# A change to a kernel

A Trainium2 kernel in raw Bass. Each change is traced through the code before it is run; then its result is given, and at the end why.

## The inputs

From the reference program:

~~~python
D_MODEL = 2048
BATCH = 1
SEQ = 512
DEPTH = 1
DEC_BATCH = 8
DEC_SEQ = 4
PAST_LEN = 4096
PAGE_SIZE = 128
D_MIX = D_MODEL
D_GLA = D_MIX // 2
GLA_HEADS = 4
GLA_DK = D_GLA // 2 // GLA_HEADS
GLA_DV = D_GLA // GLA_HEADS
GLA_RANK = 16
GLA_TAU = 16.0
GLA_CHUNK = 64
D_CONV = D_MIX // 4
CONV_W = 3
D_CM = D_MIX // 4
CM_HEADS = 4
CM_HD = D_CM // CM_HEADS
CM_CHUNK = 128
D_FF = ((8 * D_MODEL + 3 * 256 - 1) // (3 * 256)) * 256
EPS = 1e-6
IN_SIZES = (GLA_HEADS * GLA_DK, GLA_HEADS * GLA_DK, D_GLA, D_GLA, GLA_RANK,
            D_CONV, D_CONV, D_CONV, D_CM, D_CM)
D_IN = sum(IN_SIZES)
kernel_name = "hybrid_gla_shortconv_chunkmlp_step"
_drawn_inputs = setup_inputs
def setup_inputs(seed: int = 0) -> dict:
    key = jax.random.key(seed)
    ks = jax.random.split(key, 24)
    nrm = lambda k, s: jax.random.normal(k, s, dtype=jnp.float32)
    return {
        "x_prompt": nrm(ks[0], (BATCH, SEQ, D_MODEL)),
        "x_sample": nrm(ks[1], (DEC_BATCH, DEC_SEQ, D_MODEL)),
        "state_gla": nrm(ks[2], (DEPTH, DEC_BATCH, GLA_HEADS, GLA_DK, GLA_DV)),
        "state_conv": nrm(ks[3], (DEPTH, DEC_BATCH, CONV_W - 1, D_CONV)),
        "norm1_g": 1.0 + 0.05 * nrm(ks[4], (DEPTH, D_MODEL)),
        "w_in": nrm(ks[5], (DEPTH, D_MODEL, D_IN)) * D_MODEL ** -0.5,
        "w_a2": nrm(ks[6], (DEPTH, GLA_RANK, GLA_HEADS * GLA_DK)) * GLA_RANK ** -0.5,
        "b_a": 0.1 * nrm(ks[7], (DEPTH, GLA_HEADS * GLA_DK)),
        "gla_g": 1.0 + 0.05 * nrm(ks[8], (DEPTH, D_GLA)),
        "conv_w": nrm(ks[9], (DEPTH, CONV_W, D_CONV)) * CONV_W ** -0.5,
        "conv_b": 0.01 * nrm(ks[10], (DEPTH, D_CONV)),
        "cm_ln_g": 1.0 + 0.05 * nrm(ks[11], (DEPTH, D_CM)),
        "cm_ln_b": 0.01 * nrm(ks[12], (DEPTH, D_CM)),
        "cm_ws": 0.1 * nrm(ks[13], (DEPTH, CM_HEADS, CM_CHUNK, CM_CHUNK)),
        "cm_bs": 1.0 + 0.1 * nrm(ks[14], (DEPTH, CM_HEADS, CM_CHUNK)),
        "w_out": nrm(ks[15], (DEPTH, D_MIX, D_MODEL)) * D_MIX ** -0.5,
        "norm2_g": 1.0 + 0.05 * nrm(ks[16], (DEPTH, D_MODEL)),
        "w_gate": nrm(ks[17], (DEPTH, D_MODEL, D_FF)) * D_MODEL ** -0.5,
        "w_up": nrm(ks[18], (DEPTH, D_MODEL, D_FF)) * D_MODEL ** -0.5,
        "w_down": nrm(ks[19], (DEPTH, D_FF, D_MODEL)) * D_FF ** -0.5,
        "final_g": 1.0 + 0.05 * nrm(ks[20], (D_MODEL,)),
    }
def setup_inputs(seed=0):
    import zlib
    import numpy as np
    out = dict(_drawn_inputs(seed))
    spreads = {}
    factors = {'gla_g': 3.239, 'conv_b': 8.0, 'cm_ln_b': 5.759, 'cm_bs': 3.194, 'norm2_g': 2.826}
    for name, (base, spread) in spreads.items():
        noise = np.random.default_rng([zlib.crc32(name.encode()), seed]).standard_normal(out[name].shape)
        drawn = base * np.exp(spread * noise) if base else spread * noise
        out[name] = __import__('jax').numpy.asarray(drawn.astype(out[name].dtype))
    for name, factor in factors.items():
        out[name] = (out[name] * factor).astype(out[name].dtype)
    return out
~~~

## The kernel

This version passes the check below. Parts that the changes do not touch are left out, as marked.

~~~python
from contextlib import ExitStack
import concourse.bass as bass
from concourse import mybir
F32 = mybir.dt.float32
F32R = mybir.dt.float32r
I32 = mybir.dt.int32
ALU = mybir.AluOpType
ACT = mybir.ActivationFunctionType
P = 128
D = 2048
KT = D // P
TP = 512
DB, DS = 8, 4
TS = DB * DS
T = TP + TS
QB = P + DS
TH = T // 2
# ... lines 18 to 23 left out
FT = DFF // P
# ... lines 25 to 45 left out
BATCHES = KT // 4
C_B = C_OUT + NP * BATCHES
C_ST = C_B + KT
NS = FT + NCH * BATCHES
HID_FORM = (0, 3, 6, 1, 4, 2, 5)
TAIL = NS - BATCHES
C11, C22, C12, C21 = range(4)
PARTS = ((0, 1), (1, 1), (0, 0), (1, 0))
HELD = TAIL - 1
# ... lines 55 to 77 left out
def mixer_plan():
# ... lines 79 to 84 left out
    order = [piece for c in sorted(plan) for piece in plan[c]]
# ... lines 86 to 94 left out
def build(nc, xT, w_alr, w_in, w_kv, w_kc, w_oa, w_out, w_gu, w_d4, w_d3, vecs, wa2, wm, wsbd, bs, s0, cbuf, ident, tri, maskA, maskS,
          bmask, yT, gla_p, gla_s, conv_o, cmv):
    with ExitStack() as ctx:
# ... lines 98 to 104 left out
        rstd = sb("rstd", [P, T])
# ... lines 106 to 193 left out
        acc = [ctx.enter_context(nc.psum_tensor(f"acc{i}", [P, 2, 512], F32)) for i in range(2)]
        g01 = ctx.enter_context(nc.psum_tensor("g01", [P, 2, 512], F32))
        g23 = ctx.enter_context(nc.psum_tensor("g23", [P, 2, 512], F32))
        g = [g01[:, 0, :], g01[:, 1, :], g23[:, 0, :], g23[:, 1, :]]
        w_11, w_21 = w_raw[:, 0, :], w_raw[:, 1, :]
        pa, pb, pc, pd = acc[1], acc[0], g01, g23
# ... lines 200 to 208 left out
        sq4 = [b.rearrange("p (q t) -> p q t", q=2) for b in (tmp[:, 0, :], tmp[:, 1, :], gate, up)]
# ... lines 210 to 313 left out
        c_read = sem("c_read")
# ... lines 315 to 326 left out
        part_sq = sem("part_sq")
        part_add = sem("part_add")
        std_row = sem("std_row")
        factor = sem("factor")
        factor_copy = sem("factor_copy")
        out_v = sem("out_v")
        out_p = sem("out_p")
        stored = sem("stored")
        plan, order = mixer_plan()
        def number(piece):
            return order.index(piece) + 1
        def parts(kinds, piece):
            return sum(p[0] in kinds for p in order[:number(piece)])
        def landed(c, slot):
            skipped = 0 if c < C_Q else NPQ * NQ if c < C_OUT else NPQ * NQ + NP * BATCHES
            return (c - skipped) * 8 - 8 * (slot % RAW)
        def done_q(n):
            return C_Q + n + 1
        def split_q(n):
            return C_Q + n - 1
        def rhs_kv(idx, j):
            if idx in (0, 3, 5):
                k, a = 2 * j + (idx > 0), int(idx == 5)
                return op_hi[:, k, a * TH:(a + 1) * TH], op_lo[:, k, a * TH:(a + 1) * TH]
            b = T_OF[(1, 2, 4, 6).index(idx)]
            return th[:, b, j, :], tl[:, b, j, :]
        def block_kv(idx):
            return (w_11[:, 0:HQ * P], kv_s[:], kv_s[:], kv_12[:], w_11[:, 0:HQ * P], kv_s[:], kv_22[:])[idx]
        def slot_kv(n):
            return (C_Q + n) % RING
        def done(n):
            return C_ST + n + 1
        def split(n):
# ... lines 360 to 365 stand in the diff
            return C_OUT + n + 1
        def split_a(n):
            return C_OUT + n - 1
        def block_a(idx):
            return (w_11, w_s[:], w_s[:], w_12[:], w_11, w_s[:], w_22[:])[idx]
        def rows(b):
            return trunk[:, 4 * b:4 * b + 4, :].rearrange("p (q r) (t c) -> p q r t c", r=2, t=2)
        def pairs_of(s):
            return PAIRS_H[(s - FT) // BATCHES]
        def other_22(s):
            return FT + 3 <= s < TAIL and s % 2
        def home_22(s):
            return tmp[:].rearrange("p a t -> p (a t)")[:, 0:CH] if other_22(s) else w_22[:]
        def wait_22(engine, s):
            others = sum(bool(other_22(i)) for i in range(s + 1))
            if other_22(s):
                engine.wait_ge(blk_22_in, 16 * others)
            else:
                engine.wait_ge(blk_in[2], 16 * (s + 1 - others))
        def block_of(s, idx):
            return (w_11, w_s[:], w_s[:], w_12[:], w_11 if s <= FT else w_t, w_s[:], home_22(s))[idx]
        def product_at(s, pos):
            return LAST_ORDER[pos] if s == NS - 1 else HELD_ORDER[pos] if s == HELD else pos
        def held_block(s, pos):
            return s == NS - 1 and pos in (6, 8)
        def columns(s):
            return CH if s < FT else 2 * pairs_of(s) * P
        block = ctx.enter_context(nc.Block())
        @block.sync
        def _(sp):
# ... lines 396 to 508 left out
            def load_block(s, j):
# ... lines 510 to 525 left out
                elif j == 2 and FT + 3 < s <= TAIL:
# ... lines 527 to 584 left out
            for s in range(FT + 1, NS):
                for j in (1, 3, 0, 2) if s == FT + 1 else (2, 0, 1, 3) if FT + 3 <= s <= TAIL else (0, 1, 3, 2):
# ... lines 587 to 605 left out
            for i, j in enumerate((3, 2)):
                sp.dma_start(w_raw[:, i, :], w_d4[4 * (HELD - FT - 2 * BATCHES) + j]).then_inc(held_in[i], 16)
# ... lines 608 to 618 left out
        def _(pool):
# ... lines 620 to 635 left out
            for i, a in enumerate((1, 0)):
                pool.wait_ge(factor, i + 1)
                pool.wait_ge(y_scaled, KT + 4 * i)
                for k in range(NV_OUT, KT, 2):
                    y = trunk[:, k:k + 2, a * TH:(a + 1) * TH]
                    nc.gpsimd.tensor_tensor(y_out[a][k // HP][:, k % HP:k % HP + 2, :], y, rstd[:, a * TH:(a + 1) * TH].unsqueeze(1).to_broadcast([P, 2, TH]),
                                            ALU.mult).then_inc(out_p, 1)
        @block.scalar
        def _(act):
# ... lines 645 to 712 left out
            def post(kind, i):
                act.wait_ge(inter, number((kind, i)))
                last = None
                if kind == "var1":
                    last = nc.scalar.activation(two(rstd[:]), g01[:, :, 0:TH], ACT.Sqrt, bias=EPS, scale=1.0 / D)
# ... lines 718 to 720 left out
                elif kind == "z":
# ... lines 722 to 726 left out
                    for j in js:
                        last = nc.scalar.activation(loga[0:rows, j, :], loga[0:rows, j, :], ACT.Exp, scale=-1.0)
# ... lines 729 to 733 left out
                elif kind == "b":
                    w = 4 * (P if i < 4 else TS)
                    nc.scalar.activation(ex_p[:, 0:w], g[0][:, 0:w], ACT.Exp).then_inc(a_to_v, 1)
                    nc.scalar.activation(ex_n[:, 0:w], g[0][:, 0:w], ACT.Exp, scale=-1.0).then_inc(a_to_v, 1)
# ... lines 738 to 747 left out
                elif kind == "var_cm":
                    last = nc.scalar.activation(two(lnb[:]), g23[:, :, 0:TH], ACT.Sqrt, bias=EPS, scale=1.0 / (4 * P))
# ... lines 750 to 762 left out
                elif kind == "on":
                    last = nc.scalar.activation(two(orstd), g01[:, :, 0:TH], ACT.Sqrt, bias=EPS, scale=1.0 / DV)
                if last is None:
                    last = act.nop()
# ... lines 767 to 795 left out
            def mix_block_hi(s, idx):
# ... lines 797 to 801 left out
                if idx == 4:
                    act.wait_ge(acc_free, N_IN)
                    if s:
                        act.wait_ge(ca_read, 4 * (s - 1) + C22 + 1)
                    nc.scalar.copy(pb[:, :, 0:TH], pa[:, :, 0:TH]).then_inc(seeded_a, 1)
                if idx == 5:
                    if s:
                        act.wait_ge(ca_read, 4 * (s - 1) + C12 + 1)
                    else:
                        act.wait_ge(mix_done, KT)
                    nc.scalar.copy(aside[:, :, 1, :], pc[:, :, 0:TH]).then_inc(p5_aside, 1)
# ... lines 813 to 819 left out
            def bank_read_kv(s, piece):
                if s >= 2:
                    act.wait_ge(kv_read, 4 * (s - 2) + piece + 1)
            def seed_d_kv(s):
                side = slice(s % 2, s % 2 + 1)
                bank_read_kv(s, C21)
                nc.scalar.copy(pd[:, side, 0:TH], pb[:, side, 0:TH]).then_inc(seeded_d_kv, 1)
            def kv_block_hi(s, pos):
# ... lines 828 to 831 left out
                if pos == 4:
                    if s == 0:
                        act.wait_ge(acc_free, 5)
                    bank_read_kv(s, C22)
                    nc.scalar.copy(pb[:, side, 0:TH], pa[:, side, 0:TH]).then_inc(seeded_kv, 1)
                if pos == 5:
                    bank_read_kv(s, C12)
                    if s == 0:
                        act.wait_ge(sq_add, KT)
                    nc.scalar.copy(aside[:, side, 1, :], pc[:, side, 0:TH]).then_inc(p5_kv, 1)
# ... lines 842 to 873 left out
            for c in range(C_T, C_OUT):
                act.wait_ge(chunk_done, c + 1)
                if c >= C_OUT - 4:
# ... lines 877 to 883 left out
                    continue
# ... lines 885 to 888 left out
                        post(kind, i)
                if c == OSQ_AT:
                    act.wait_ge(post_v, parts(V_KINDS, ("p", PAIRS - 1)))
                    act.wait_ge(post_a, parts(A_KINDS, ("p", PAIRS - 1)))
                    out_squares(0)
                split_hi(c + 4, c + 4)
                if c == MIX_SINGLE_AT:
                    mix_single_hi()
                if c + 2 in QS_AT:
                    split_s0_hi(QS_AT.index(c + 2))
            def square(src, n):
                if n >= 2:
                    act.wait_ge(hsq_add, n if n < KT else n + 1)
                nc.scalar.activation(tmp[:, n % 2, :], src, ACT.Square).then_inc(hsq_done, 1)
            def residual_out(m):
                act.wait_ge(acc_free, N_IN + m + 1)
                nc.scalar.mul(trunk[:, m, :], hst[:, m % 4, :], vec[:, V_G2 + m:V_G2 + m + 1]).then_inc(xg_done, 1)
            def single_hi(i):
                act.wait_ge(xg_done, 2 * i + 2)
                nc.scalar.copy(sg_hi[:, 0, i, :], xg[:, i, 0, :])
                nc.scalar.copy(sg_hi[:, 1:3, i, :], xg[:, i, 2:4, :]).then_inc(sg_h, 1)
            def last_single_hi(i):
                act.wait_ge(xg_done, KT - 1 + i)
                b = slice(0, 1) if i == 0 else slice(1, 3)
                t = slice(0, 1) if i == 0 else slice(2, 4)
                nc.scalar.copy(sg_hi[:, b, T_LAST, :], xg[:, T_LAST, t, :]).then_inc(sg_h, 1)
            def form_t_hi(f, at, end, made):
                act.wait_ge(chunk_done, C_B if f < 2 else C_ST)
                act.wait_ge(t_made, made)
                nc.scalar.copy(opf_hi[:, f, at:end], xg[:, at:end, T_OF[f], :]).then_inc(t_hi, 1)
# ... lines 919 to 925 stand in the diff
                bank_read(s, C21)
                nc.scalar.copy(pd[:, sides(s), 0:TH], pb[:, sides(s), 0:TH]).then_inc(seeded_d, 1)
            def bank_copy(s, idx):
                act.wait_ge(chunk_done, done(at(s) + idx - 4))
                if idx == 1 and s >= 2 and s - 1 != HELD:
                    seed_d(s - 1)
                if idx == 0 and s == 1:
                    act.wait_ge(chunk_done, done(4))
                    seed_d(0)
                if idx == 4:
                    bank_read(s, C22)
                    nc.scalar.copy(pb[:, sides(s), 0:TH], pa[:, sides(s), 0:TH]).then_inc(seeded, 1)
                if idx == 5:
                    if s == 0:
                        act.wait_ge(h_out, 16 * HK)
                    if s > FT:
                        act.wait_ge(summed, s - FT)
                    else:
                        bank_read(s, C12)
                    to_sbuf(up_sb[:, :, 1, :], pc, s, p5_out)
                if idx == 6:
                    to_sbuf(up_sb[:, :, 0, :], pb, s, u2_out)
            def block_hi(s, idx, copied=False):
                n = at(s) + idx
                if not copied:
                    bank_copy(s, idx)
                which = product_at(s, idx)
                src = block_of(s, which)
                if held_block(s, idx):
                    i = (6, 8).index(idx)
# ... lines 956 to 988 left out
            def part_square(i):
# ... lines 990 to 992 left out
                nc.scalar.activation(sq4[i], part_of(i), ACT.Square).then_inc(part_sq, 1)
            def part_gain(i):
                act.wait_ge(part_sq, i + 1)
# ... lines 996 to 999 left out
            def last_square(q):
                act.wait_ge(y_part, 4 + q)
                nc.scalar.activation(sq4[3][:, q, :], part_of(3)[:, q, :], ACT.Square).then_inc(part_sq, 1)
            def last_gain(q):
                act.wait_ge(part_sq, 4 + q)
# ... lines 1005 to 1060 left out
            def std():
                act.wait_ge(var_done, 1)
                for a, t in enumerate((pc, pd)):
                    last = nc.scalar.activation(rstd[:, a * TH:(a + 1) * TH], t[:, 1, 0:TH], ACT.Sqrt, bias=EPS,
                                                scale=1.0 / D)
                last.then_inc(std_done, 1)
            for s in range(1, NS - 1):
                for idx in range(NP if s != HELD else len(HELD_ORDER)):
                    if s == HELD and idx >= 3:
# ... lines 1070 to 1073 left out
                        continue
# ... lines 1075 to 1090 left out
                    if s > TAIL and idx >= 3:
                        finish(4 * (s - 1 - TAIL) + idx - 3)
            def row_std(a, sums, n):
                act.wait_ge(var_done, n)
                nc.scalar.activation(rstd[:, a * TH:(a + 1) * TH], sums, ACT.Sqrt, bias=EPS, scale=1.0 / D)\
                    .then_inc(std_row, 1)
            def copy_factor(a, bank, n):
                act.wait_ge(factor, n)
                nc.scalar.copy(bank, rstd[:, a * TH:(a + 1) * TH]).then_inc(factor_copy, 1)
# ... lines 1100 to 1119 left out
            act.wait_ge(c_read, 4 * NS + 4 + 2)
# ... lines 1121 to 1125 left out
            row_std(1, pc[:, 1, 0:TH], 2)
            copy_factor(1, pc[:, 0, 0:TH], 1)
# ... lines 1128 to 1132 left out
            row_std(0, pa[:, 0, 0:TH], 3)
            copy_factor(0, pa[:, 1, 0:TH], 2)
        @block.tensor
        def _(pe):
# ... lines 1137 to 1197 left out
            def piece(kind, i):
# ... lines 1199 to 1216 left out
                if kind == "var1":
                    pe.wait_ge(zeroed, 4)
                    pe.wait_ge(sq_add, KT)
                    last = ones_product(g01, rstd[:])
# ... lines 1221 to 1316 left out
            banks = (pa, pc, pb, pa, pb, pc, pd)
            def tile_half(c):
                t, half = tile_of(c), c % 2
                chunk(c, c, t, t, range(HK * half, HK * (half + 1)), half == 0, half == 1)
                for kind, i in plan.get(c, ()):
                    piece(kind, i)
            def kv_product(s, pos):
# ... lines 1324 to 1327 left out
                if idx is None:
                    for bank, m, a in ((pa, 0, 0), (pc, 0, 1), (pb, 1, 1), (pd, 1, 0)):
                        if bank is pc:
# ... lines 1331 to 1351 left out
            for s in range(NQ):
                for pos in range(NPQ):
                    if pos == 0 and s < 2:
                        pe.wait_ge(acc_free, 4)
                    elif pos == 0:
                        pe.wait_ge(kv_read, 4 * (s - 2) + C11 + 1)
                    elif pos == 1 and s < 2:
                        pe.wait_ge(post_a, 1)
                    elif pos == 1:
                        pe.wait_ge(kv_read, 4 * (s - 2) + C12 + 1)
# ... lines 1362 to 1386 left out
            for s in range(BATCHES):
                for idx in range(NP):
# ... lines 1389 to 1394 left out
                    elif idx == 0:
                        pe.wait_ge(ca_read, 4 * (s - 1) + C11 + 1)
                    elif idx == 1 and s:
                        pe.wait_ge(ca_read, 4 * (s - 1) + C12 + 1)
# ... lines 1399 to 1406 left out
                    if s == 0 and idx in (1, 2, 4, 6):
                        pe.wait_ge(ta_rdy, (1, 2, 4, 6).index(idx) + 1)
                    mix_product(s, idx)
            pe.wait_ge(op_rdy, KT + HK)
            with pe.Fori(0, KT // 4) as i:
                for s in range(4):
                    pe.wait_ge(ca_read, 4 * (BATCHES - 1) + (C11, C22)[s % 2] + 1)
# ... lines 1414 to 1443 left out
            def quad(c, n, s, first=False, second=False):
                side = (n // NP) % 2
                for idx in range(NP):
                    ready = None
                    if idx == 0:
                        pe.wait_ge(c_read, s * 4 + C11 + 1)
# ... lines 1450 to 1455 left out
                    elif idx == 1 and not first:
                        pe.wait_ge(c_read, s * 4 + C12 + 1)
# ... lines 1458 to 1465 left out
                    if second and idx == 1:
                        pe.wait_ge(std_done, 1)
                    if first and idx == 1:
                        pe.wait_ge(t_rdy, 6)
                    if first and idx == 2:
                        def ready(j):
                            if j == T_LAST:
                                pe.wait_ge(t_rdy, 7)
                    if first and idx in (3, 5):
                        pe.wait_ge(sg_rdy, T_LAST + 2)
                    if first and idx == 4:
                        pe.wait_ge(t_rdy, 8)
                    if first and idx == 6:
                        pe.wait_ge(t_rdy, 9)
                    if first and idx == 0:
                        pe.wait_ge(hi_ready, C_ST - 1)
                        pe.wait_ge(sg_rdy, 1)
                        nc.tensor.matmul(pd[:, 0, 0:TH], w_hi[:, C_ST % RING, 0:P], form_hi[0][:, 0, :], start=True,
                                         stop=True, skip_group_check=True)
                    product(c + idx, n + idx, (side,), HK, ready=ready)
                    if first and idx == NP - 1:
                        pe.wait_ge(hsq_add, KT + 1)
                        for a, t in enumerate((pc, pd)):
                            last = nc.tensor.matmul(t[:, 1, 0:TH], onesf[:], rstd[:, a * TH:(a + 1) * TH],
                                                    start=True, stop=True, skip_group_check=True)
                        last.then_inc(var_done, 1)
            for q in range(4):
                quad(C_ST + NP * q, NP * q, q, first=q == 0, second=q == 1)
            with pe.Fori(1, FT // 4) as i:
                for q in range(4):
# ... lines 1496 to 1504 stand in the diff
                    pe.wait_ge(u2_out, s + 1)
                elif idx == 5:
                    pe.wait_ge(p5_out, s + 1)
                elif idx == 6:
                    pe.wait_ge(seeded_d, seeds_d(s))
            for s in range(FT, NS - 1):
                ch, b = divmod(s - FT, BATCHES)
                for pos, idx in enumerate(HELD_ORDER if s == HELD else range(NP)):
                    down_wait(s, idx)
                    if b == 0:
                        pe.wait_ge(form_in[idx], 32 * (ch + 1))
                    product(C_ST + at(s) + pos, at(s) + pos, (0, 1), PAIRS_H[ch], 4 * (ch % 2), which=idx)
            def square_sums(out, bufs, start=True, stop=True):
                for i, buf in enumerate(bufs):
                    last = nc.tensor.matmul(out, onesf[:], buf, start=start and i == 0,
                                            stop=stop and i == len(bufs) - 1, skip_group_check=True)
                if stop:
                    last.then_inc(var_done, 1)
            n, read = at(NS - 1), 4 * NS + 4
            h, e, e_held = PAIRS_H[NCH - 1], 4 * ((NCH - 1) % 2), 4 * ((NCH - 2) % 2)
            for pos, idx in enumerate(HELD_ORDER + (3,)):
                down_wait(NS - 1, idx)
                product(C_ST + n + pos, n + pos, (0, 1), h, e, which=idx)
            product(C_ST + n + 6, n + 6, (0,), h, e_held, which=3, ends=False)
            pe.wait_ge(c_read, read + 1)
            pe.wait_ge(part_add, 1)
            square_sums(pc[:, 1, 0:TH], (rstd[:, TH:T],))
            product(C_ST + n + 6, n + 6, (1,), h, e_held, which=3)
            down_wait(NS - 1, 6)
            product(C_ST + n + 7, n + 7, (0, 1), h, e, which=6)
# ... lines 1535 to 1542 stand in the diff
        @block.vector
        def _(dve):
            own, took = Count(), Count()
            def chain(ins):
                ins.then_inc(v_own, 1)
                dve.wait_ge(v_own, own.up())
            def take():
                dve.wait_ge(a_to_v, took.up())
            def f32(ap):
                return ap.bitcast(F32)
            def split_lo(c, slot):
                dve.wait_ge(hi_ready, c - 1)
                nc.vector.tensor_tensor(w_lo[:, slot % RING, :], w_raw[:, slot % RAW, :],
                                        f32(w_hi[:, slot % RING, :]), ALU.subtract).then_inc(lo_ready, 1)
            def op_lo_scaled(k, n, gcol):
                dve.wait_ge(op_h, n)
                nc.vector.scalar_tensor_tensor(out=op_lo[:, k, :], in0=trunk[:, k, :], scalar=vec[:, gcol:gcol + 1],
                                               in1=f32(op_hi[:, k, :]), op0=ALU.mult, op1=ALU.subtract)\
                    .then_inc(op_rdy, 1)
            dve.wait_ge(alr_hi, 1)
            nc.vector.tensor_tensor(alw[:, :, RANK:2 * RANK], al_raw.rearrange("p (k m) -> p k m", k=KT),
                                    f32(alw[:, :, 0:RANK]), ALU.subtract).then_inc(alr_w, 1)
            for k in range(KT):
                op_lo_scaled(k, k + 1, V_G1 + k)
                if k == 1:
                    dve.wait_ge(first_hi, 1)
                    nc.vector.tensor_tensor(w_lo[:, 2, 0:CH // 2], w_raw[:, 0, 0:CH // 2], f32(w_hi[:, 2, 0:CH // 2]),
                                            ALU.subtract).then_inc(first_lo, 1)
                    dve.wait_ge(hi_ready, 1)
                    nc.vector.tensor_tensor(w_lo[:, 2, CH // 2:], w_raw[:, 0, CH // 2:], f32(w_hi[:, 2, CH // 2:]),
                                            ALU.subtract).then_inc(lo_ready, 1)
# ... lines 1574 to 1590 left out
            for k in range(KT):
                dve.wait_ge(sq_done, k + 1)
                if k == 0:
                    nc.vector.tensor_copy(rstd[:], tmp[:, 0, :]).then_inc(sq_add, 1)
                else:
                    dve.wait_ge(sq_add, k)
                    nc.vector.tensor_tensor(rstd[:], rstd[:], tmp[:, k % 2, :], ALU.add).then_inc(sq_add, 1)
# ... lines 1598 to 1611 left out
            def normalised(out, src, rows=P):
                nc.vector.tensor_tensor(out, src[0:rows, :, 0:TH], two(rstd[0:rows, :]), ALU.mult)\
# ... lines 1614 to 1657 left out
            def post(kind, i):
                dve.wait_ge(inter, number((kind, i)))
                last = None
                if kind == "var1":
                    dve.wait_ge(post_a, parts(A_KINDS, (kind, i)))
                    chain(nc.vector.reciprocal(rstd[:], rstd[:]))
                    dve.wait_ge(acc_free, 1)
                    last = nc.vector.tensor_tensor(alr, alr, rstd[0:2 * RANK, :], ALU.mult)
# ... lines 1666 to 1827 left out
                if last is None:
                    last = dve.nop()
# ... lines 1830 to 1862 left out
            def evac(t):
                if t < T_CONV:
# ... lines 1865 to 1867 left out
                    dve.nop().then_inc(v_to_a, 1)
# ... lines 1869 to 1884 left out
                else:
# ... lines 1886 to 1889 left out
                    dve.nop().then_inc(v_to_a, 1)
# ... lines 1891 to 1919 left out
            def kv_outputs(s, piece):
                q, y = s % 2, kv[:, s]
                dve.wait_ge(chunk_done, done_q(NPQ * s + (5, 5, 6, 7)[piece]))
                if piece == C11:
                    nc.vector.tensor_tensor(y[:, 0, 0:TH], pa[:, q, 0:TH], rstd[:, 0:TH], ALU.mult).then_inc(kv_read, 1)
                elif piece == C22:
# ... lines 1926 to 1928 left out
                elif piece == C12:
                    dve.wait_ge(u2_kv, s + 1)
                    nc.vector.tensor_tensor(y[:, 0, TH:T], pc[:, q, 0:TH], aside[:, q, 0, :], ALU.add).then_inc(kv_read, 1)
                    dve.wait_ge(kv_read, 4 * s + C12 + 1)
                    nc.vector.tensor_tensor(y[:, :, TH:T], y[:, :, TH:T],
                                            rstd[:, TH:T].unsqueeze(1).to_broadcast([P, 2, TH]), ALU.mult)\
                        .then_inc(kv_out, 1)
                else:
                    nc.vector.tensor_tensor(y[:, 1, 0:TH], pd[:, q, 0:TH], rstd[:, 0:TH], ALU.mult).then_inc(kv_read, 1)
# ... lines 1938 to 1976 left out
            def mix_outputs(s, piece):
                y = rows(s)
                dve.wait_ge(chunk_done, done_a(NP * s + (3, 4, 5, 6)[piece]))
                if piece == C11:
                    out, bank = y[:, :, 0, 0, :], pa
                elif piece == C22:
                    dve.wait_ge(seeded_da, s + 1)
                    out, bank = y[:, :, 1, 1, :], pb
                elif piece == C12:
                    out, bank = y[:, :, 0, 1, :], pc
# ... lines 1987 to 1989 left out
            def mix_summands(s):
                y = rows(s)
                dve.wait_ge(ca_read, 4 * s + C22 + 1)
# ... lines 1993 to 2010 left out
            for s in range(NQ):
                for pos in range(NPQ):
                    if pos == 1 and s:
                        kv_outputs(s - 1, C11)
                    if pos == 2 and s:
                        kv_outputs(s - 1, C12)
                    if pos == 3 and s:
                        kv_outputs(s - 1, C21)
# ... lines 2019 to 2026 left out
                    if pos == 1 and s:
                        kv_outputs(s - 1, C22)
# ... lines 2029 to 2033 left out
            kv_outputs(NQ - 1, C11)
            dve.wait_ge(kv_read, 4 * (NQ - 1) + C11 + 1)
            dve.nop().then_inc(acc_free, T_CV - 6)
            kv_outputs(NQ - 1, C22)
            dve.wait_ge(kv_read, 4 * (NQ - 1) + C22 + 1)
            dve.nop().then_inc(acc_free, 1)
            split_lo(C_T + 1, C_T + 1)
            kv_outputs(NQ - 1, C12)
            split_lo(C_T + 2, C_T + 2)
            kv_outputs(NQ - 1, C21)
            split_lo(C_T + 3, C_T + 3)
            nc.vector.tensor_tensor(qT[:, 0, :], q_first, rstd[:], ALU.mult)
            nc.vector.tensor_tensor(qT[:, 1:4, :], qT[:, 1:4, :], rstd[:].unsqueeze(1).to_broadcast([P, 3, T]), ALU.mult)
            for c in range(C_T, C_OUT):
                dve.wait_ge(chunk_done, c + 1)
                if c >= C_OUT - 4:
# ... lines 2050 to 2061 left out
                    continue
# ... lines 2063 to 2072 left out
                if c + 2 in QS_AT:
                    split_s0_lo(QS_AT.index(c + 2))
# ... lines 2075 to 2080 left out
            def add_square(n):
# ... lines 2082 to 2084 left out
                nc.vector.tensor_tensor(rstd[:], rstd[:], tmp[:, n % 2, :], ALU.add).then_inc(hsq_add, 1)
# ... lines 2086 to 2115 left out
            def block_lo(s, idx):
                n = at(s) + idx
                src = w_raw[:, (6, 8).index(idx), :] if held_block(s, idx) else block_of(s, product_at(s, idx))
                w, slot = columns(s), (C_ST + n) % RING
                dve.wait_ge(hi_ready, split(n))
                nc.vector.tensor_tensor(w_lo[:, slot, 0:w], src[:, 0:w], f32(w_hi[:, slot, 0:w]), ALU.subtract)\
                    .then_inc(lo_ready, 1)
            def sum_block(s, i):
                w = columns(s)
                if i == 0:
                    dve.wait_ge(blk_in[1], 16 * (s + 1))
                    wait_22(dve, s)
                    if s:
                        dve.wait_ge(lo_ready, split(at(s) - 2))
                    out, x, y, op = w_s, w_21, home_22(s), ALU.add
                elif i == 1:
                    dve.wait_ge(lo_ready, split(at(s) + 1))
                    out, x, y, op = w_s, w_s, w_11, ALU.subtract
                elif i == 2 and s > FT:
                    dve.wait_ge(hid_done, FT)
                    dve.wait_ge(lo_ready, split(at(s - 1) + 4))
                    out, x, y, op = w_t, w_11, w_21, ALU.subtract
                elif i == 2:
                    out, x, y, op = w_11, w_11, w_21, ALU.subtract
                else:
                    dve.wait_ge(blk_in[3], 16 * (s + 1))
                    dve.wait_ge(lo_ready, split(at(s) + 2))
                    out, x, y, op = w_s, w_12, w_s, ALU.subtract
                nc.vector.tensor_tensor(out[:, 0:w], x[:, 0:w], y[:, 0:w], op).then_inc(s_made, 1)
            def summands(s):
                y = rows((s - FT) % BATCHES)
                dve.wait_ge(c_read, 8 + 4 * s + (C21 + 1 if s < TAIL else C22 + 1 if s < NS - 1 else 0))
# ... lines 2148 to 2151 left out
            def outputs(s, piece):
                q, n, up_q = s % 2, at(s), up_sb[:, s % 2]
                b = (s - FT) % BATCHES
                dve.wait_ge(chunk_done, done(n + ((6, 4, 3, 8) if s == NS - 1 else (0, 4, 3, 4) if s == HELD else (3, 4, 5, 6))[piece]))
                if s < FT:
                    if piece == C11:
                        if s == 0:
                            dve.wait_ge(h_out, 16 * HK)
                            dve.wait_ge(std_done, 1)
                            chain(nc.vector.reciprocal(rstd[:], rstd[:]))
                        else:
                            dve.wait_ge(hid_done, s)
                        nc.vector.tensor_tensor(gate[:, 0:TH], pa[:, q, 0:TH], rstd[:, 0:TH], ALU.mult)\
                            .then_inc(c_read, 1)
                    elif piece == C22:
                        dve.wait_ge(p5_out, s + 1)
                        dve.wait_ge(seeded_d, s + 1)
                        nc.vector.tensor_tensor(up[:, TH:T], pb[:, q, 0:TH], up_q[:, 1, :], ALU.add)\
                            .then_inc(c_read, 1)
                    elif piece == C12:
                        dve.wait_ge(u2_out, s + 1)
                        nc.vector.tensor_tensor(gate[:, TH:T], pc[:, q, 0:TH], up_q[:, 0, :], ALU.add)\
                            .then_inc(c_read, 1)
                        dve.wait_ge(c_read, 8 + 4 * s + C12 + 1)
                        nc.vector.tensor_tensor(gu[:, :, TH:T], gu[:, :, TH:T],
                                                rstd[:, TH:T].unsqueeze(1).to_broadcast([P, 2, TH]), ALU.mult)\
                            .then_inc(gate_in, 1)
                    else:
                        nc.vector.tensor_tensor(up[:, 0:TH], pd[:, q, 0:TH], rstd[:, 0:TH], ALU.mult)\
                            .then_inc(c_read, 1)
                    return
                y = rows(b)
                if piece == C11:
                    if s < FT + BATCHES:
                        dve.wait_ge(h_in[b], 16)
                    if s == HELD:
                        dve.wait_ge(seeded, s + 1)
                    nc.vector.tensor_tensor(y[:, :, 0, 0, :], y[:, :, 0, 0, :], pa[:, :, 0:TH], ALU.add)\
                        .then_inc(c_read, 1)
                elif piece == C22 and s == HELD:
                    nc.vector.tensor_tensor(y[:, :, 1, :, :], y[:, :, 1, :, :],
# ... lines 2193 to 2198 stand in the diff
                        dve.wait_ge(seeded_d, seeds_d(s))
                    nc.vector.tensor_tensor(y[:, :, 1, 1, :], y[:, :, 1, 1, :], pb[:, :, 0:TH], ALU.add)\
                        .then_inc(c_read, 1)
                elif piece == C12:
                    nc.vector.tensor_tensor(y[:, :, 0, 1, :], y[:, :, 0, 1, :], pc[:, :, 0:TH], ALU.add)\
                        .then_inc(c_read, 1)
                else:
                    nc.vector.tensor_tensor(y[:, :, 1, 0, :], y[:, :, 1, 0, :], pd[:, :, 0:TH], ALU.add)\
                        .then_inc(c_read, 1)
                    if TAIL <= s < NS - 1:
                        dve.wait_ge(c_read, 8 + 4 * s + C21 + 1)
                        dve.nop().then_inc(y_done, 1)
                if s == NS - 1:
                    dve.wait_ge(c_read, 8 + 4 * s + (C12, C22, C11, C21).index(piece) + 1)
                    dve.nop().then_inc(y_part, 1)
            def last_output(q):
                if q == 0:
                    dve.wait_ge(side_done, 1)
                else:
                    dve.wait_ge(chunk_done, done(at(NS - 1) + 8))
                y = rows(BATCHES - 1)[:, q, 1, 0, :]
                nc.vector.tensor_tensor(y, y, pd[:, q, 0:TH], ALU.add).then_inc(c_read, 1)
                dve.wait_ge(c_read, 4 * NS + 8 + q)
                dve.nop().then_inc(y_part, 1)
            def hidden(q):
                dve.wait_ge(gate_act, q + 1)
                dve.wait_ge(c_read, 8 + 4 * q + C21 + 1)
                nc.vector.tensor_tensor(hid[:, 2 * (q % 2):2 * (q % 2) + 2, :], two(gate),
                                        two(up), ALU.mult).then_inc(hid_done, 1)
            def hidden_forms(q):
                dve.wait_ge(hid_h, q // 2 + 1)
# ... lines 2230 to 2236 left out
            nc.vector.memset(rstd[:], 0.0).then_inc(hsq_add, 1)
# ... lines 2238 to 2241 left out
            for s in range(BATCHES):
                for idx in range(NP):
                    if idx == 0 and s:
                        mix_outputs(s - 1, C11)
                    if idx == 1 and s:
                        mix_outputs(s - 1, C12)
                    if idx == 2 and s:
                        mix_outputs(s - 1, C21)
# ... lines 2250 to 2255 left out
                    if idx == 0 and s:
                        mix_outputs(s - 1, C22)
# ... lines 2258 to 2270 left out
            mix_outputs(last, C11)
            split_lo(C_B + 1, C_B + 1)
            mix_outputs(last, C22)
            mix_summands(last)
            split_lo(C_B + 2, C_B + 2)
            mix_outputs(last, C12)
            split_lo(C_B + 3, C_B + 3)
            mix_outputs(last, C21)
            dve.wait_ge(ca_read, 4 * BATCHES)
            for c in range(C_B, C_ST):
# ... lines 2281 to 2283 left out
                if m == KT - 2:
                    dve.wait_ge(acc_free, N_IN + KT - 1)
                    dve.nop().then_inc(c_read, 1)
# ... lines 2287 to 2293 left out
                else:
                    if m == KT - 4:
                        sum_block(0, 0)
                    block_lo(0, m - KT + 4)
                    if m == KT - 3:
                        sum_block(0, 1)
                        sum_block(0, 2)
# ... lines 2301 to 2315 left out
            dve.nop().then_inc(c_read, 7)
            block_lo(0, 3)
            last_single_lo(1)
            last_difference(1, 3, 1, 2)
            last_difference(3, 3, 0, 3)
            last_difference(2, 2, 3, 4)
            form_t_lo(1, T_LAST, HK, 7)
            block_lo(0, 4)
            form_t_lo(2, 0, HK, 8)
            sum_block(0, 3)
            add_square(KT - 3)
            block_lo(0, 5)
            block_lo(0, 6)
            form_t_lo(3, 0, HK, 9)
            add_square(KT - 2)
            add_square(KT - 1)
            block_lo(1, 0)
            sum_block(1, 0)
            block_lo(1, 1)
            sum_block(1, 1)
            sum_block(1, 2)
            block_lo(1, 2)
            block_lo(1, 3)
            sum_block(1, 3)
            block_lo(1, 4)
            block_lo(1, 5)
            outputs(0, C11)
            block_lo(1, 6)
            outputs(0, C22)
            outputs(0, C12)
            outputs(0, C21)
            hidden(0)
            for s in range(2, NS - 1):
# ... lines 2349 to 2359 stand in the diff
                        outputs(s - 1, C22)
                        sum_block(s, 0)
                        if s > TAIL:
                            summands(s - 1)
                    if idx == 1:
                        sum_block(s, 1)
                        sum_block(s, 2)
                    if s == HELD and idx == 2:
                        sum_block(s, 3)
                    if idx == 2 and FT < s <= TAIL:
                        summands(s - 1)
                    if idx == 3 and s != HELD:
                        sum_block(s, 3)
                    if idx == 4 and s <= FT:
                        hidden(s - 1)
                    if idx == 5 and s <= FT and s % 2 == 0:
                        hidden_forms(s - 1)
                    if s > TAIL and idx >= 4:
                        add_square(KT + 4 * (s - 1 - TAIL) + idx - 4)
                    if s > TAIL + 1 and idx == 0:
                        add_square(KT + 4 * (s - 1 - TAIL) - 1)
                    if s == FT + 2 and idx == NP - 1:
                        nc.vector.memset(rstd[:], 0.0).then_inc(hsq_add, 1)
            def add_part(i):
                half = rstd[:, PARTS[i][1] * TH:(PARTS[i][1] + 1) * TH]
                dve.wait_ge(part_sq, i + 1)
                for q in range(2):
                    chain(nc.vector.tensor_tensor(half, half, sq4[i][:, q, :], ALU.add))
            def row_factor(a, n):
                half = rstd[:, a * TH:(a + 1) * TH]
                dve.wait_ge(std_row, n)
                nc.vector.reciprocal(half, half).then_inc(factor, 1)
            def scale(a, bank, ks):
                dve.wait_ge(factor_copy, 2 - a)
                dve.wait_ge(y_scaled, KT - 4)
                for k in ks:
                    y = trunk[:, k:k + 2, a * TH:(a + 1) * TH]
                    nc.vector.tensor_tensor(y_out[a][k // HP][:, k % HP:k % HP + 2, :], y,
                                            bank.unsqueeze(1).to_broadcast([P, 2, TH]), ALU.mult).then_inc(out_v, 1)
            last = NS - 1
            outputs(last - 1, C11)
            block_lo(last, 0)
            outputs(last - 1, C22)
            sum_block(last, 0)
            summands(last - 1)
            add_square(KT + 7)
            outputs(last - 1, C12)
            block_lo(last, 1)
            sum_block(last, 1)
            sum_block(last, 2)
            outputs(last - 1, C21)
            block_lo(last, 2)
            sum_block(last, 3)
            add_square(KT + 8)
            block_lo(last, 3)
            add_square(KT + 9)
            block_lo(last, 4)
            summands(last)
            block_lo(last, 5)
            add_square(KT + 10)
            outputs(last, C12)
            add_square(KT + 11)
            outputs(last, C22)
            block_lo(last, 6)
            dve.wait_ge(hsq_add, 2 * KT - 2)
            add_part(0)
# ... lines 2426 to 2438 stand in the diff
            scale(1, pc[:, 0, 0:TH], (6, 8))
            row_factor(0, 2)
            scale(0, pa[:, 1, 0:TH], range(0, NV_OUT, 2))
INS = ("xT", "w_alr", "w_in", "w_kv", "w_kc", "w_oa", "w_out", "w_gu", "w_d4", "w_d3", "vecs", "wa2", "wm", "wsbd", "bs", "s0", "cbuf",
       "ident", "tri", "maskA", "maskS", "bmask")
OUTS = (("yT", (P, 2, KT, TH)), ("gla_p", (HEADS, DK, DV)), ("gla_s", (HEADS, 2, P, 4 * DV)),
        ("conv_o", (P, 4, 2 + 2 * DB)), ("cmv", (P, 4, TS)))
def kernel(**inputs):
    import numpy as np
    import concourse.bacc as bacc
    from concourse.bass_utils import run_bass_kernel_spmd
    a = {k: np.asarray(x) for k, x in inputs.items()}
    def feature_major(x):
        return x.reshape(x.shape[0], -1, P).transpose(2, 1, 0)
    def tiles(w):
        k, m = w.shape
        return w.reshape(2, k // P // 2, P, m // P, P).transpose(3, 0, 2, 1, 4).reshape(m // P * 2, P, -1)
    x = np.concatenate([a["x_prompt"].reshape(TP, D), a["x_sample"].reshape(TS, D)])
    w = a["w_in"][0]
    parts, at = [], 0
    for n in (HEADS * DK, HEADS * DK, HEADS * DV, HEADS * DV, RANK, 512, 512, 512, 512, 512):
        parts.append(w[:, at:at + n])
        at += n
    wq, wk, wv, wr, wal, wcb, wcc, wch, wcu, wcv = parts
    conv = np.concatenate([y[:, i * P:(i + 1) * P] for i in range(4) for y in (wcc, wch, wcb)], axis=1)
    win = tiles(np.concatenate([wq, wcv, conv, wcu, wr], axis=1))
    wo = a["w_out"][0].reshape(KT, P, D)[MIX_ORDER].reshape(D, D)
    def blocks(w):
        k, m = w.shape
        return w.reshape(k // (2 * P), 2, P, m // P, P).transpose(3, 1, 2, 0, 4).reshape(m // P * 2, P, -1)
    kv = np.concatenate([wk, wv], axis=1)
# ... lines 2470 to 2525 left out
~~~

## The check

Each version is built for the chip and then run in the instruction-level simulator with its race detector on. The run must end, and the outputs must be finite and agree with the reference within bounds. A version can fail by a data race, a semaphore race, a deadlock, NaN or inf, wrong values, a read of memory that it has not written, or a refusal by the build. The simulator fills memory that was never written with NaN and refuses most reads of bytes that still belong to an earlier tile. The race detector takes semaphore waits and drains, with what follows from them, as order. Queue order serves between TensorE's matmuls and transposes, except in the row-tile case below; on another engine it does not order a compute instruction's write after an earlier compute instruction's read, whatever the distance. It also counts as data races, when nothing orders them, two engines on one PSUM bank and 32-partition quadrant, reads included; two matmuls from different row tiles of one tiling mode into one bank and quadrant; and two Pool instructions in which different Q7 cores both read or both write the same 16 partitions, the cores being counted from each operand's start partition. A wait on an engine's compute instruction covers its earlier compute instructions. Most reads of SBUF or PSUM bytes last written under another tensor's name are refused, padding included.

## Change 1, to the kernel above

~~~diff
--- before.py
+++ after.py
@@ -360,6 +360,8 @@
             return C_ST + n - 1
         def at(s):
             return NP * s - (len(LAST_ORDER) - NP if s > HELD else 0)
+        def read_at(s, piece):
+            return 4 * s + 8 + ((C11, C12, C22, C21).index(piece) if s == HELD else piece) + 1
         def seeds_d(s):
             return s + 1 - (s > HELD)
         def done_a(n):
@@ -919,7 +921,7 @@
             def sides(s):
                 return slice(s % 2, s % 2 + 1) if s < FT else slice(0, 2)
             def bank_read(s, piece):
-                act.wait_ge(c_read, 4 * s + piece + (1 if s < FT else 5))
+                act.wait_ge(c_read, 4 * s + piece + 1 if s < FT else read_at(s - 1, piece))
             def to_sbuf(out, bank, s, ready):
                 nc.scalar.copy(out[:, sides(s)], bank[:, sides(s), 0:TH]).then_inc(ready, 1)
             def seed_d(s):
@@ -1496,9 +1498,9 @@
                     quad(i * (4 * NP) + (C_ST + NP * q), NP * q, i * 4 + q)
             def down_wait(s, idx):
                 if idx == 0:
-                    pe.wait_ge(c_read, 4 * s + C11 + 5)
+                    pe.wait_ge(c_read, read_at(s - 1, C11))
                 elif idx == 1:
-                    pe.wait_ge(c_read, 4 * s + C12 + 5)
+                    pe.wait_ge(c_read, read_at(s - 1, C12))
                 elif idx == 2:
                     pe.wait_ge(seeded, s + 1)
                 elif idx == 4:
@@ -1535,8 +1537,8 @@
             product(C_ST + n + 8, n + 8, (0,), h, e_held, which=6, ends=False).then_inc(side_done, 1)
             product(C_ST + n + 8, n + 8, (1,), h, e_held, which=6)
             pe.wait_ge(c_read, read + 3)
-            pe.wait_ge(part_add, 2)
-            square_sums(pa[:, 0, 0:TH], (rstd[:, 0:TH],), stop=False)
+            pe.wait_ge(part_sq, 3)
+            square_sums(pa[:, 0, 0:TH], (rstd[:, 0:TH], sq4[2][:, 0, :], sq4[2][:, 1, :]), stop=False)
             for q in range(2):
                 pe.wait_ge(part_sq, 4 + q)
                 square_sums(pa[:, 0, 0:TH], (sq4[3][:, q, :],), start=False, stop=q == 1)
@@ -2193,6 +2195,7 @@
                                             pb[:, :, 0:TH].unsqueeze(2).to_broadcast([P, 2, 2, TH]), ALU.add)\
                         .then_inc(c_read, 1)
                 elif piece == C21 and s == HELD:
+                    dve.wait_ge(c_read, read_at(s, C22))
                     dve.nop().then_inc(c_read, 1)
                 elif piece == C22:
                     if s < NS - 1:
@@ -2349,11 +2352,21 @@
                 for idx in range(NP if s != HELD else len(HELD_ORDER)):
                     if idx == 0:
                         outputs(s - 1, C11)
-                    if idx == 1:
+                    if idx == 1 and s != TAIL:
                         outputs(s - 1, C12)
-                    if idx == 2:
+                    if idx == 2 and s != TAIL:
                         outputs(s - 1, C21)
                     block_lo(s, idx)
+                    if s == TAIL and idx < 2:
+                        if idx == 0:
+                            sum_block(s, 0)
+                            outputs(s - 1, C12)
+                        else:
+                            sum_block(s, 1)
+                            outputs(s - 1, C22)
+                            outputs(s - 1, C21)
+                            sum_block(s, 2)
+                        continue
                     if idx == 0:
                         if s >= 3 and s % 2 and s <= FT + 1:
                             hidden_t_lo(s - 2)
@@ -2426,13 +2439,10 @@
             add_part(1)
             dve.nop().then_inc(part_add, 1)
             block_lo(last, 7)
+            block_lo(last, 8)
             row_factor(1, 1)
             outputs(last, C11)
-            scale(1, pc[:, 0, 0:TH], (0,))
-            block_lo(last, 8)
-            add_part(2)
-            dve.nop().then_inc(part_add, 1)
-            scale(1, pc[:, 0, 0:TH], (2,))
+            scale(1, pc[:, 0, 0:TH], (0, 2))
             last_output(0)
             scale(1, pc[:, 0, 0:TH], (4,))
             last_output(1)
~~~

### Trace

1. Hunks in order.
- `read_at(s, piece)`: new helper giving the `c_read` value for one piece of one `s`, with a permuted order for `HELD`.
- `bank_read` (ACT) takes `read_at(s - 1, piece)` for `s >= FT`.
- `down_wait` (PE) idx 0 and 1 take `read_at(s - 1, ...)`.
- PE tail: the `part_add` 2 wait becomes `part_sq` 3. `sq4[2]` (`gate`) halves join the sum into `pa[:, 0, 0:TH]`.
- `outputs(HELD, C21)`: a `c_read` wait before the nop.
- DVE loop: at `s == TAIL`, idx 0 and 1 are reordered, then `continue`.
- DVE tail: `block_lo(last, 8)` moves before `row_factor(1, 1)`; `add_part(2)` and the second `part_add` go; the scales (0,) and (2,) merge.

2. Constants. D_FF = 22*256 = 5632, so FT = 44; KT = 16, TH = 272, BATCHES = 4. TAIL = NS-4 and HELD = NS-5. PE runs `HELD_ORDER + (3,)` at positions n to n+5, since n+6 follows, so HELD has 5 products. `at` subtracts `len(LAST_ORDER) - NP` = 2 beyond HELD, which agrees with 7-5. Thus at(TAIL) = at(HELD)+5.

3. Does `read_at` equal the old values for other s? Old PE wait: `4 * s + C11 + 5`. New: 4(s-1)+8+0+1 = 4s+5. For C12 old 4s+7, new 4(s-1)+8+2+1 = 4s+7. `bank_read` old 4s+piece+5, new the same; at s = FT the call is read_at(43, piece), also unchanged. The conditional binds as the whole sum `4 * s + piece + 1` against `read_at`, so s < FT keeps its old value. Only s = TAIL differs.

4. Does the order issued on DVE match the permutation? At TAIL idx 0: `outputs(s - 1, C11)`, `block_lo`, `sum_block(s, 0)`, `outputs(s - 1, C12)`. At idx 1: `block_lo`, `sum_block(s, 1)`, C22, C21, `sum_block(s, 2)`. The increments over base 8+4*HELD are C11 +1, C12 +2, C22 +3, C21 +4. The tuple `(C11, C12, C22, C21).index(piece)` + 1 gives exactly these. The guards `s != TAIL` prevent a second C12 or C21, and `continue` skips the common C22, so HELD contributes four.

5. Can the C21 nop increment early? A nop is a sequencer instruction, and the Trainium skill's PSUM page says its increment does not show that earlier engine work completed. C22's `tensor_tensor` now stands directly before it. The new `dve.wait_ge(c_read, read_at(s, C22))` waits for +3, which only C11, C12 and C22 together can reach. The nop then makes +4, so no waiter for +3 or +4 is met by the wrong increment.

6. Banks at the HELD to TAIL boundary. PE product 0 of TAIL writes `pa` after +1, C11's read; C11 itself waits `seeded` for the ACT read of `pa`. Product 1 writes `pc` after +2, C12's read. ACT's seed `pb` from `pa` waits read_at(HELD, C22) = +3, after DVE has read `pb`. Had the old number 4s+6 remained it would have meant C12, but the helper replaces it in `bank_read`. `seed_d(TAIL)` waits +4 through C21; HELD does not run product 6 into `pd`, and its last reader is earlier still. No bank conflict appears.

7. Does the delay of C22 close a cycle? `outputs(HELD, C22)` waits the product at at(HELD)+4. Before it DVE now performs `block_lo(TAIL, 1)` and `sum_block(TAIL, 1)`. These need ACT's `block_hi(TAIL, 1)`, whose `bank_copy` waits `done(at(s) + idx - 4)` = at(HELD)+2, and `s - 1 != HELD` skips `seed_d`. ACT first waits for HELD's C22 in `bank_copy` idx 4. The TAIL blocks 0 to 3 need only sums 0 and 1, issued before C22, and sum 2 feeds block 4 through `w_t`. Sum 2 follows C22 and C21, which need only HELD's products. No printed wait runs backward. ACT's special HELD lines are left out; their relation to C22 is not assumed.

8. SBUF order after the reorder. C12 writes y rows `0, 1`; C22 writes `1, :`; the ranges are disjoint. `summands(HELD)` at idx 2 waits 8+4*HELD+4, all four pieces. `w_s`: sum 0 precedes block 1; sum 1 waits `lo_ready` for block at+1, which implies both the hi and the lo reader finished; `block_lo(2)` follows hi_ready. `s_made` order stays 0, 1, 2, 3. The skipped idx 0 body holds `hidden_t_lo` only for s <= FT+1 and `summands` only for s > TAIL, so nothing needed at TAIL is lost. The later idx 0 condition also excludes TAIL.

9. PE tail: are the `sq4[2]` bytes written, and is half 0 of `rstd` final? `part_square` i = 0, 1, 2 gives `part_sq` 1, 2, 3; `last_square` gives 4, 5. All come from ACT. The wait for 3 covers `nc.scalar.activation(sq4[i], ...)` for i = 2. `sq4[2]` is `gate` seen as [P, 2, 272]; each operand is [P, 272] in SBUF, shaped as `sq4[3]` (from `up`), already used. Output is 272 fp32 columns, within one bank.

10. Half 0 of `rstd` lost its ordering through `part_add` 2. Does another wait carry it? DVE waits `hsq_add, 2 * KT - 2` = 30: two memsets, 16 squares and KT..KT+11, 12 more, total 30, all complete. Then `add_part(0)` and `add_part(1)`, both half 1 by `PARTS`, are chained, then `part_add` 1. PE waits `part_add, 1` before its first square sum, so the final add_square is ordered. No DVE write to half 0 occurs until `row_factor(0, 2)`, after `std_row` 2.

11. Sum value. The first matmul starts, the next two accumulate, and the two q matmuls finish with stop at q == 1. The set is: accumulated rows, part 2's two rows, and the last two rows. `add_part(2)` is gone, so part 2 is counted once. `var_done` reaches 1, 2, then 3 and `row_std(0, ..., 3)` still waits for 3, covering the PE reads before ACT overwrites half 0. The write to `pa` waits c_read read+3: C12, C22, C11. C11 has read `pa` by then.

12. Does `block_lo(last, 8)` before `row_factor(1, 1)` hang? It waits for ACT's hi block 8. If that were after `copy_factor(1, ...)`, which waits `factor` 1, there would be a cycle. The calls are in omitted lines. The printed chain alone, `row_std(1)` on `var_done` 2, then `copy_factor`, shows no hi block between. After `copy_factor` five lines are omitted, and part 2 and the last squares belong there because they depend on C11, which DVE issues after `row_factor`. No printed line places hi 8 there; this stays the chief uncertainty.

13. Removed waits. `scale(1, ..., (0, 2))` itself waits `factor_copy` 1 and `y_scaled` 12, covering k 0 to 3. `last_output(0)` rewrites rows `1, 0`, last written by DVE before the chained `add_part(1)`, so that order remains. PE's `part_sq` 3 comes from C11, which needs `std_row` 1, `var_done` 2, `part_add` 1 and product n+6: all earlier on PE.

14. Weighing. The riskiest new access is ACT's seed of `pb` at TAIL after the changed C22 order; `read_at(s - 1, piece)` with +3 closes it. The new `gate` operand is closed by `pe.wait_ge(part_sq, 3)`. A hang over hi block 8 is only possible in unseen lines. The forecast is a pass.

Verdict before the run: it passes the check (chance of passing: 83 in 100).

### Result

The version passed the check. It also gave the right result on a Trainium2 chip.

## Why change 1 passed

A near version failed with a semaphore race:

~~~text
SemaphoreRace: Activation (I-4371) waits for semaphore $212 c_read >= 263, which can be met by DVE (I-20750) (incremented it to 263) and also by DVE (I-20752) (incremented it to 264): on hardware the wait may pass after either.
~~~

From that version to this one:

~~~diff
--- before.py
+++ after.py
@@ -2196,4 +2196,5 @@
                         .then_inc(c_read, 1)
                 elif piece == C21 and s == HELD:
+                    dve.wait_ge(c_read, read_at(s, C22))
                     dve.nop().then_inc(c_read, 1)
                 elif piece == C22:
~~~

Rule, from the near run's message: an increment that a `c_read` wait does not count must be ordered after that wait or after the increments that it counts. The Trainium skill's PSUM page gives the mechanism: a nop runs on the sequencer, which waits only for dispatch of prior instructions, not for their completion.

The message's 263 equals 8 + 4*63 + 3, so HELD is 63 and 263 is `read_at(63, C22)`. The new TAIL branch issues `outputs(s - 1, C22)` and then `outputs(s - 1, C21)`, whose nop makes 264. The near version lacked only `dve.wait_ge(c_read, read_at(s, C22))`. Its nop, likely I-20752, could therefore raise `c_read` before the C22 add, likely I-20750. The ACT wait on 263 is likely `bank_read(s, C22)` at TAIL idx 4, just before the copy from `pa` into `pb`. It could then pass while DVE was still reading `pb`. The new wait lets the nop run only after C22's own increment, so 263 means C22.

In the kernel before the change the same nop had no such wait. There, C12's add came before `block_lo(s, 1)`, and `sum_block(s, 1)` waited on `lo_ready` at `split(at(s) + 1)` before C21. A wait on an engine's compute instruction covers its earlier compute instructions, so the add was complete. The reorder puts nothing of that kind between C22 and C21.

The trace in hindsight. The forecast was right. Step 5 decided it: the nop proves nothing about completion and the added wait does. Step 14 is false where it says "`read_at(s - 1, piece)` with +3 closes it": the near version has the same threshold, 263, and raced; the wait before the nop closes it. These counts hold: 30 for `hsq_add`, at(TAIL) = at(HELD)+5, and 279 for `read + 3`.

The pass settles step 12's doubt about hi block 8 (no hang). Among the steps resting on left-out lines: 6 (HELD's products and `pd`, since `HELD_ORDER` is not printed), 9 (calls of `part_square`), 12 and 13 (`y_scaled`).

To carry over. When a reorder puts a nop's semaphore increment right after an engine instruction that increments the same semaphore, check that the nop is ordered after that instruction's own increment, as by a wait for its count, or after each wait that counts that increment but not the nop's, and name the waits that used to stand between the two.
